# A change to a kernel

A Trainium2 kernel in raw Bass. Each change is traced through the code before it is run; then its result is given, and at the end why.

## The inputs

From the reference program:

~~~python
D_MODEL = 1024
BATCH = 1
SEQ = 1024
DEPTH = 1
DEC_BATCH = 1
DEC_SEQ = 64
PAST_LEN = 512
CHUNK = 64
D_MIX = D_MODEL
D_SSM = D_MIX // 2
D_CONV = D_MIX - D_SSM
SSM_GROUP = 16
N_SSM_GROUPS = D_SSM // SSM_GROUP
SSM_STATE = 64
CONV_WIDTH = 3
CONV_HEADS = 8
D_PROJ = D_SSM + 3 * D_CONV
N_EXPERTS = 64
TOP_K = 6
N_EXPERT_GROUPS = 8
TOPK_GROUPS = 4
D_EXPERT = 256
D_SHARED = D_EXPERT
ROUTED_SCALE = 2.5
MOE_BLOCK = 128
DEEPNORM_ALPHA = (2.0 * DEPTH) ** 0.25
DEEPNORM_BETA = (8.0 * DEPTH) ** -0.25
LN_EPS = 1e-5
RMS_EPS = 1e-6
kernel_name = 'hybrid_s5_shortconv_moe_stream'
~~~

The reference program's inputs, by name, type and shape:

~~~text
x_prompt: float32 [1, 1024, 1024]
x_sample: float32 [1, 64, 1024]
state_ssm_re: float32 [1, 1, 32, 64]
state_ssm_im: float32 [1, 1, 32, 64]
cache_conv: float32 [1, 1, 2, 512]
ln_in_g: float32 [1024]
ln_in_b: float32 [1024]
w_in: float32 [1, 1024, 2048]
lam_re: float32 [1, 32, 64]
lam_im: float32 [1, 32, 64]
log_dt: float32 [1, 32]
ssm_b_re: float32 [1, 32, 64, 16]
ssm_b_im: float32 [1, 32, 64, 16]
ssm_c_re: float32 [1, 32, 16, 64]
ssm_c_im: float32 [1, 32, 16, 64]
ssm_d: float32 [1, 512]
w_glu: float32 [1, 512, 512]
b_glu: float32 [1, 512]
conv_w: float32 [1, 3, 512]
beta_ssm: float32 [1, 512]
beta_conv: float32 [1, 512]
w_out: float32 [1, 1024, 1024]
ln1_g: float32 [1, 1024]
ln1_b: float32 [1, 1024]
w_router: float32 [1, 1024, 64]
router_bias: float32 [1, 64]
w_gate: float32 [1, 64, 1024, 256]
w_up: float32 [1, 64, 1024, 256]
w_down: float32 [1, 64, 256, 1024]
ws_gate: float32 [1, 1024, 256]
ws_up: float32 [1, 1024, 256]
ws_down: float32 [1, 256, 1024]
ln2_g: float32 [1, 1024]
ln2_b: float32 [1, 1024]
~~~

## The kernel

This version passes the check below. Parts that the changes do not touch are left out, as marked.

~~~python
from contextlib import ExitStack
import numpy as np
import concourse.bass as bass
from concourse import mybir
ALU = mybir.AluOpType
ACT = mybir.ActivationFunctionType
F32 = mybir.dt.float32
F32R = mybir.dt.float32r
I32 = mybir.dt.int32
BF16 = mybir.dt.bfloat16
P = 128
D = 1024
KD = D // P
N_PROMPT = 1024
N_SAMPLE = 64
N_TOK = N_PROMPT + N_SAMPLE
N_TILES = (N_TOK + P - 1) // P
LAST_ROWS = N_TOK - (N_TILES - 1) * P
ROWS = N_TILES * P
D_HALF = 512
KH = D_HALF // P
GROUPS = 32
GC = 16
STATE = 64
GT = P // GC
T = 8
NK = N_TOK // T
NKP = N_PROMPT // T
# ... lines 29 to 36 left out
TOK_CHUNKS = [(0, CW), (CW, CW), (2 * CW, N_TOK - 2 * CW)]
# ... lines 38 to 74 left out
def trunk_stage(nc, io, keep, co):
    with ExitStack() as ctx:
# ... lines 77 to 87 left out
        crow = m.sb("crow", [P, KH, P])
        crow_sw = m.sb("crow_sw", [P, KH, P])
# ... lines 90 to 107 left out
        def dup(dst, src, order):
            return [(dst[:, 64 * h:64 * h + 64], src[w]) for h, w in enumerate(order)]
        @block.sync
        def _(sp):
# ... lines 112 to 114 left out
            for k, (src, order) in enumerate((
                    (lr, (0, 1)), (li, (0, 1)), (h0, (0, 1)), (h0, (1, 0)))):
                slot = (0, 1, 3, 4)[k]
                for dst, s in dup(rows[:, slot, :], src, order):
                    sp.dma_start(dst, s).then_inc(s_par, 16)
            with nc.allow_non_contiguous_dma(reason="a column of step sizes"):
# ... lines 121 to 130 left out
        def _(act):
# ... lines 132 to 135 left out
            c_re = io.ssm_c_re[0].rearrange("(m g) c p -> (g c) m p", m=KH)
            c_im = io.ssm_c_im[0].rearrange("(m g) c p -> (g c) m p", m=KH)
# ... lines 138 to 186 left out
        def _(pe):
# ... lines 188 to 194 left out
            for v, src in enumerate((crow, crow_sw)):
                for k in range(KH):
# ... lines 197 to 209 left out
        def _(v):
# ... lines 211 to 302 left out
            tt(tmp[2], ai, lr, ALU.mult)
            link(tt(tmp[3], ar1, li, ALU.mult))
            tt(tmp[0], tmp[0], tmp[1], ALU.add)
            link(tt(tmp[2], tmp[3], tmp[2], ALU.subtract))
            qr, nqi = t[:, 0, :], t[:, 1, :]
            tt(qr, tmp[0], den, ALU.mult)
            link(tt(nqi, tmp[2], den, ALU.mult))
            layer_norm(7)
            sg = co.sign[:, 0:1]
            link(ts(nqi, nqi, sg, None, ALU.mult))
            tt(co.nsi[:, :, :], pi[:, :, :], sg.unsqueeze(2).to_broadcast([P, GROUPS, 9]), ALU.mult)
            tt(co.prs[:, :, :], pr[:, :, :], sg.unsqueeze(2).to_broadcast([P, GROUPS, 9]), ALU.mult)
            link(ts(co.npi[:, :, :], pi[:, :, :], -1.0, None, ALU.mult))
            layer_norm(8)
            v.wait_ge(s_b, 32)
            v.tensor_copy(bsw[0:64, :, :], bs[64:128, :, :])
            link(v.tensor_copy(bsw[64:128, :, :], bs[0:64, :, :]))
            qrb, nqb = bc(qr, 2, GC), bc(nqi, 2, GC)
            tt(tb[:, 0], bs[:, :, :], qrb, ALU.mult)
            link(tt(tb[:, 1], bsw[:, :, :], nqb, ALU.mult))
            link(tt(co.bb[:, :, :], tb[:, 0], tb[:, 1], ALU.add))
            layer_norm(9)
            tt(tb[:, 0], bsw[:, :, :], qrb, ALU.mult)
            link(tt(tb[:, 1], bs[:, :, :], nqb, ALU.mult))
            link(tt(co.bbsw[:, :, :], tb[:, 0], tb[:, 1], ALU.subtract))
            layer_norm(10)
            tt(tmp[0], h0, pr[:, :, 8], ALU.mult)
            link(tt(tmp[1], h0sw, co.nsi[:, :, 8], ALU.mult))
            v.tensor_copy(co.h0[:, :], h0)
            link(tt(co.ah0[:, :], tmp[0], tmp[1], ALU.subtract))
            v.tensor_copy(co.turn[:, 0, :], cos)
            v.tensor_copy(co.turn[:, 1, :], sin)
            v.tensor_copy(co.turn[:, 2, :], mag)
            for k, dst in enumerate((co.cs, co.csw)):
                v.wait_ge(s_part, 2 + k)
                v.tensor_copy(dst[:, :], pso[:, 1 + k, :])
def mixing_stage(nc, io, keep, co):
    with ExitStack() as ctx:
        m = Pools(nc, ctx, "mix")
        RING = 3
        hT = keep.hT
        gT, ycT = keep.gT[:, :, 0:N_TOK], keep.ycT[:, :, 0:N_TOK]
        win = m.sb("win", [P, RING, KD, P])
        v_sb = m.sb("v", [P, N_TOK])
        gb = m.sb("gb", [P, N_TOK])
        cv = m.sb("cv", [P, N_TOK + 4])
        SAMPLE = N_PROMPT + 2
        cacheT = m.sb("cacheT", [P, KH, 2])
        taps = m.sb("taps", [P, KH, 3])
        u = m.sb("u", [P, GT, NK])
        bt = m.sb("bt", [P, GT, P])
        btsw = m.sb("btsw", [P, GT, P])
        bp = m.sb("bp", [P, GT, P])
        c1 = m.sb("c1", [P, GT, (T + 1) * GC])
        c2 = m.sb("c2", [P, GT, T * GC])
        toep = m.sb("toep", [P, GT, P])
        kf = m.sb("kf", [GC, GT, 2 * T, GC])
        dd = m.sb("dd", [GC, GROUPS, GC])
        t1, t2 = m.sb("t1", [P, GT * (T + 1) * GC]), m.sb("t2", [P, GT * (T + 1) * GC])
        cos, sin, dec = (m.sb(n, [P, GT, NK]) for n in ("cos", "sin", "dec"))
        q1, q2 = m.sb("q1", [P, GT * NKP // 2]), m.sb("q2", [P, GT * NKP // 2])
        w, g = m.sb("w", [P, GT, NK]), m.sb("g", [P, GT, NK])
        hc, hs = m.sb("hc", [P, GT, NK]), m.sb("hs", [P, GT, NK])
        y = m.sb("y", [P, GT, NK])
        fin = m.sb("fin", [P, 2, 2, GROUPS])
        swap = m.sb("swap", [P, P])
        fo = m.sb("fo", [GROUPS, 2, P])
        proj = m.ps("proj", [P, 3, 512])
        sb = m.ps("ssm", [P, 4, 512])
        misc = m.ps("misc", [P, 512])
        s_w = [m.sem(f"w{i}") for i in range(RING)]
        s_small, s_const = m.sem("small"), m.sem("const")
        s_proj, s_pact, s_pdve = m.sem("proj"), m.sem("pact"), m.sem("pdve")
        s_uout = [m.sem(f"uout{c}") for c in range(KH)]
        s_uin, s_yout, s_yin = m.sem("uin"), m.sem("yout"), m.sem("yin")
        s_bp, s_bpt, s_bt, s_c, s_k, s_kev, s_kdma, s_toep = (
            m.sem(n) for n in ("bp", "bpt", "bt", "c", "k", "kev", "kdma", "toep"))
        s_tab, s_bu, s_app, s_hch, s_y, s_yev = (m.sem(n) for n in ("tab", "bu", "app", "hch", "y", "yev"))
        s_rot, s_gel = m.sem("rot"), m.sem("gel")
        s_cv, s_gbr, s_conv = m.sem("cv"), m.sem("gbr"), m.sem("conv")
# ... lines 383 to 391 stand in the diff
        for kind, _ in tiles:
            for _ in TOK_CHUNKS:
                if kind == "gc":
                    dve_n += 1
                    emptied.append((s_pdve, dve_n))
                else:
                    act_n += 1
                    emptied.append((s_pact, act_n))
        first = {o: 3 * i for i, o in enumerate(tiles)}
        pact_after = {o: emptied[first[o] + 2][1] for o in tiles}
        @block.sync
        def _(sp):
            def weight(i):
                kind, c = tiles[i]
                if i >= RING:
                    sp.wait_ge(s_proj, 3 * (i - RING) + 3)
                col = (column[kind] + c) * P
                sp.dma_start(win[:, i % RING, :, :],
                             io.w_in[0].rearrange("(k p) n -> p k n", p=P)[:, :, col:col + P]).then_inc(s_w[i % RING], 16)
            sent = [0]
            def weights(n):
                while sent[0] < min(n, len(tiles)):
                    weight(sent[0])
                    sent[0] += 1
            weights(3)
            with nc.allow_non_contiguous_dma(reason="per-channel rows"):
                sp.dma_start(cacheT[:, :, 0], io.cache_conv[0, 0, 0].rearrange("(c p) -> p c", p=P)).then_inc(s_small, 16)
                sp.dma_start(cacheT[:, :, 1], io.cache_conv[0, 0, 1].rearrange("(c p) -> p c", p=P)).then_inc(s_small, 16)
                for k in range(3):
                    sp.dma_start(taps[:, :, k], io.conv_w[0, k].rearrange("(c p) -> p c", p=P)).then_inc(s_small, 16)
            sp.dma_start(dd[:, :, :], io.ssm_d[0].rearrange("(g c) -> g c", c=GC).partition_broadcast(GC)).then_inc(s_small, 16)
            done = 0
            for kind, c in order:
                if kind in column:
                    done += 1
# ... lines 427 to 439 stand in the diff
                                     kf[:, :, T - s:2 * T - s, :]).then_inc(s_toep, 16)
                if kind == "Y":
                    sp.wait_ge(s_yev, 3 * (c + 1))
                    yd = io.yd[c * P:(c + 1) * P, :].rearrange("(g c) (t k) -> t c g k", g=GT, t=T)
                    for s in range(T):
                        sp.dma_start(yd[s], y[GC * s:GC * (s + 1), :, :]).then_inc(s_yout, 16)
                    sp.wait_ge(s_yout, 16 * T * (c + 1))
                    sp.dma_start(gT[:, c, :], io.yd[c * P:(c + 1) * P, :]).then_inc(s_yin, 16)
                weights(done + 3)
            n_out = 0
            sp.wait_ge(s_finc, 2)
            for k, (re, im) in enumerate(((io.out_ssm_re_p, io.out_ssm_im_p), (io.out_ssm_re_s, io.out_ssm_im_s))):
                sp.dma_start(re[0, 0], fo[:, k, 0:STATE]).then_inc(s_out, 16)
                sp.dma_start(im[0, 0], fo[:, k, STATE:P]).then_inc(s_out, 16)
                n_out += 2
            sp.wait_ge(s_out, 16 * n_out)
            sp.wait_ge(s_cvout, 16 * 4 * KH)
            sp.wait_ge(s_yin, 16 * KH)
        @block.scalar
        def _(act):
            n = 0
            for kind, c in order:
                if kind in ("u", "v", "gb"):
                    for (lo, ln) in TOK_CHUNKS:
                        i = first[(kind, c)] + TOK_CHUNKS.index((lo, ln))
                        act.wait_ge(s_proj, i + 1)
                        src = proj[:, i % 3, 0:ln]
                        if kind == "u":
                            dst = gT[:, c, :].rearrange("p (s k) -> p k s", s=T)[:, lo // T:(lo + ln) // T, :]
                            src = src.rearrange("p (k s) -> p k s", s=T)
                        elif kind == "v":
                            dst = v_sb[:, lo:lo + ln]
                            if c and lo == 0:
                                act.wait_ge(s_cv, c)
                        else:
                            dst = gb[:, lo:lo + ln]
# ... lines 476 to 482 stand in the diff
                        act.wait_ge(s_bpt, 2 * c + h + 1)
                        src = sb[:, h, :].rearrange("p (g q) -> p g q", g=4)
                        act.activation(bt[:, 4 * h:4 * h + 4, :], src, ACT.Copy).then_inc(s_bt, 1)
                        act.activation(btsw[:, 4 * h:4 * h + 4, 0:64], src[:, :, 64:128], ACT.Copy).then_inc(s_bt, 1)
                        act.activation(btsw[:, 4 * h:4 * h + 4, 64:128], src[:, :, 0:64], ACT.Copy).then_inc(s_bt, 1)
                if kind == "Y":
                    if c:
                        act.wait_ge(s_yout, 16 * T * c)
                    for j, (g0, gn) in enumerate(TRIPLES):
                        act.wait_ge(s_y, 3 * c + j + 1)
                        act.activation(y[:, g0:g0 + gn, :], sb[:, j, 0:gn * NK].rearrange("p (g k) -> p g k", g=gn),
                                       ACT.Copy).then_inc(s_yev, 1)
        @block.gpsimd
        def _(pool):
            link = chain(pool, s_g)
            def product(outr, outi, ar, ai, br, bi, t):
                link(pool.tensor_tensor(t[0], ar, br, ALU.mult))
                link(pool.tensor_tensor(t[1], ai, bi, ALU.mult))
                link(pool.tensor_tensor(t[2], ar, bi, ALU.mult))
                link(pool.tensor_tensor(t[3], ai, br, ALU.mult))
                link(pool.tensor_tensor(outr, t[0], t[1], ALU.subtract))
                link(pool.tensor_tensor(outi, t[2], t[3], ALU.add))
            def unit(c, s, t):
                link(pool.tensor_tensor(t[0], c, c, ALU.mult))
                link(pool.tensor_tensor(t[1], s, s, ALU.mult))
                link(pool.tensor_tensor(t[2], t[0], t[1], ALU.add))
                link(pool.tensor_scalar(t[2], t[2], -0.5, 1.5, ALU.mult, ALU.add))
                link(pool.tensor_tensor(c, c, t[2], ALU.mult))
                link(pool.tensor_tensor(s, s, t[2], ALU.mult))
            cr, ci, mg = (co.turn[:, k, :] for k in range(3))
            tmp = [q1[:, k * GROUPS:(k + 1) * GROUPS] for k in range(4)]
            for k in range(3):
                link(pool.tensor_tensor(mg, mg, mg, ALU.mult))
                product(cr, ci, cr, ci, cr, ci, tmp)
                unit(cr, ci, tmp)
            link(pool.tensor_copy(co.decay[:, :], mg))
            for lvl in range(7):
                link(pool.tensor_copy(co.er[:, :, lvl], cr))
                link(pool.tensor_scalar(co.eis[:, :, lvl], ci, co.sign[:, 0:1], None, ALU.mult))
                if lvl < 6:
                    product(cr, ci, cr, ci, cr, ci, tmp)
                    unit(cr, ci, tmp)
            link(pool.memset(kf[:, :, :, :], 0.0))
            link(pool.memset(cv[:, 0:2], 0.0))
            link(pool.memset(hc[:, :, 0:1], 0.0))
            link(pool.memset(hs[:, :, 0:1], 0.0))
            link(pool.memset(hs[:, :, NKP:NKP + 1], 0.0))
            link(pool.memset(swap[:, :], 0.0))
            link(pool.affine_select(out=swap[:, :], in_=swap[:, :], compare_op=ALU.not_equal, fill=-1.0,
                                    base=-64, pattern=[[-1, P]], channel_multiplier=1))
            link(pool.affine_select(out=swap[:, :], in_=swap[:, :], compare_op=ALU.not_equal, fill=1.0,
                                    base=64, pattern=[[-1, P]], channel_multiplier=1))
            pool.wait_ge(s_small, 16 * 6)
# ... lines 536 to 543 stand in the diff
                link(pool.memset(sin[:, :, 0:1], 0.0))
                for lvl in range(7):
                    n = 1 << lvl
                    er, ei = bc(co.er[:, gs, lvl], 2, n), bc(co.eis[:, gs, lvl], 2, n)
                    a, b = (t[:, 0:GT * n].rearrange("p (g k) -> p g k", g=GT) for t in (q1, q2))
                    link(pool.tensor_tensor(a, cos[:, :, 0:n], er, ALU.mult))
                    link(pool.tensor_tensor(b, sin[:, :, 0:n], ei, ALU.mult))
                    link(pool.tensor_tensor(cos[:, :, n:2 * n], a, b, ALU.subtract))
                    link(pool.tensor_tensor(a, sin[:, :, 0:n], er, ALU.mult))
                    link(pool.tensor_tensor(b, cos[:, :, 0:n], ei, ALU.mult))
                    link(pool.tensor_tensor(sin[:, :, n:2 * n], a, b, ALU.add))
                link(pool.tensor_copy(cos[:, :, NKP:NK], cos[:, :, 0:NK - NKP]))
                link(pool.tensor_copy(sin[:, :, NKP:NK], sin[:, :, 0:NK - NKP]))
                link(pool.tensor_copy(dec[:, :, :], bc(co.decay[:, gs], 2, NK)))
# ... lines 558 to 570 stand in the diff
            for kind, c in order:
                if kind in column:
                    i = tiles.index((kind, c))
                    pe.wait_ge(s_w[i % RING], 16 * (i // RING + 1))
                    for lo, ln in TOK_CHUNKS:
                        if pn >= 3:
                            pe.wait_ge(*emptied[pn - 3])
                        for k in range(KD):
                            mm = pe.matmul(proj[:, pn % 3, 0:ln], win[:, i % RING, k, :], hT[:, k, lo:lo + ln],
# ... lines 580 to 586 stand in the diff
                    for h in range(2):
# ... lines 588 to 593 stand in the diff
                            gi = 4 * h + q
                            mm = pe.matmul(sb[0:GC, 2 + h, q * P:(q + 1) * P], co.bb[:, GT * c + gi, :],
# ... lines 596 to 605 stand in the diff
                            pe.matmul(sb[:, a, q * NK:(q + 1) * NK], bt[:, g0 + q, :], u[:, g0 + q, :],
                                      start=True, stop=True)
                        for q in range(gn):
                            mm = pe.matmul(sb[:, b, q * NK:(q + 1) * NK], btsw[:, g0 + q, :], u[:, g0 + q, :],
                                           start=True, stop=True)
                        mm.then_inc(s_bu, 1)
                if kind == "Y":
                    pe.wait_ge(s_toep, 16 * T * (c + 1))
                    pe.wait_ge(s_rot, c + 1)
                    for j, (g0, gn) in enumerate(TRIPLES):
                        for q in range(gn):
                            o, gi = sb[:, j, q * NK:(q + 1) * NK], g0 + q
                            pe.matmul(o, toep[:, gi, :], u[:, gi, :], start=True, stop=False)
                            pe.matmul(o, c1[:, gi, GC:(T + 1) * GC], hc[:, gi, :], start=False, stop=False)
                            mm = pe.matmul(o, c2[:, gi, :], hs[:, gi, :], start=False, stop=True)
                        mm.then_inc(s_y, 1)
            pe.wait_ge(s_fin, KH)
            for k in range(2):
                pe.matmul(misc[0:GROUPS, k * P:(k + 1) * P], fin[:, k, 0, :], keep.ident[:, :], start=True, stop=False)
                mm = pe.matmul(misc[0:GROUPS, k * P:(k + 1) * P], fin[:, k, 1, :], swap[:, :], start=False, stop=True)
            mm.then_inc(s_finp, 1)
        @block.vector
        def _(v):
            link = chain(v, s_v)
            tt, ts, stt = v.tensor_tensor, v.tensor_scalar, v.scalar_tensor_tensor
            v.wait_ge(s_small, 16 * 6)
            def coefficients(c):
                gs = slice(GT * c, GT * (c + 1))
                a = t1[:, 0:GT * T * GC].rearrange("p (g s c) -> p g s c", g=GT, s=T)
                b = t2[:, 0:GT * T * GC].rearrange("p (g s c) -> p g s c", g=GT, s=T)
                def shaped(x, n):
                    return x[:, 0:GT * n * GC].rearrange("p (g s c) -> p g s c", g=GT, s=n)
                if c:
                    v.wait_ge(s_bpt, 2 * c)
                tt(a, bc(co.bb[:, gs, :], 2, T), bc(co.pr[:, gs, 0:T][:, :, ::-1], 3, GC), ALU.mult)
                link(tt(b, bc(co.bbsw[:, gs, :], 2, T), bc(co.nsi[:, gs, 0:T][:, :, ::-1], 3, GC), ALU.mult))
                link(tt(bp[:, :, :].rearrange("p g (s c) -> p g s c", c=GC), a, b, ALU.subtract), s_bp)
                if c:
                    v.wait_ge(s_y, 3 * c)
                cs = co.cs[:, P * c:P * (c + 1)].rearrange("p (g c) -> p g c", c=GC)
                csw = co.csw[:, P * c:P * (c + 1)].rearrange("p (g c) -> p g c", c=GC)
                a9, b9 = shaped(t1, T + 1), shaped(t2, T + 1)
                link(tt(a9, bc(cs, 2, T + 1), bc(co.prs[:, gs, :], 3, GC), ALU.mult))
                link(tt(b9, bc(csw, 2, T + 1), bc(co.npi[:, gs, :], 3, GC), ALU.mult))
                link(tt(c1[:, :, :].rearrange("p g (s c) -> p g s c", c=GC), a9, b9, ALU.add))
# ... lines 651 to 656 stand in the diff
                    v.wait_ge(s_toep, 16 * T * c)
                for h in range(2):
                    cp = v.tensor_copy(kf[:, 4 * h:4 * h + 4, T:2 * T, :],
                                       sb[0:GC, 2 + h, :].rearrange("p (g s c) -> p g s c", g=4, s=T))
                cp.then_inc(s_kev, 1)
                v.wait_ge(s_kev, c + 1)
                tt(kf[:, :, T, :], kf[:, :, T, :], dd[:, gs, :], ALU.add).then_inc(s_kdma, 1)
            def scan(c):
                gs = slice(GT * c, GT * (c + 1))
                v.wait_ge(s_tab, c + 1)
                for j, (g0, gn) in enumerate(TRIPLES):
                    a, b = (0, 1) if j % 2 == 0 else (2, 3)
                    v.wait_ge(s_bu, 3 * c + j + 1)
                    x1 = t1[:, g0 * NK:(g0 + gn) * NK].rearrange("p (g k) -> p g k", g=gn)
                    x2 = t2[:, g0 * NK:(g0 + gn) * NK].rearrange("p (g k) -> p g k", g=gn)
                    pa = sb[:, a, 0:gn * NK].rearrange("p (g k) -> p g k", g=gn)
                    pb = sb[:, b, 0:gn * NK].rearrange("p (g k) -> p g k", g=gn)
                    tt(x1, pa, cos[:, g0:g0 + gn, :], ALU.mult)
                    link(tt(x2, pb, sin[:, g0:g0 + gn, :], ALU.mult), s_hch)
                flat = [x[:, 0:GT * NK].rearrange("p (g k) -> p g k", g=GT) for x in (t1, t2)]
                link(tt(w[:, :, :], flat[0], flat[1], ALU.add))
                link(tt(w[:, :, NKP], w[:, :, NKP], co.ah0[:, gs], ALU.add))
                link(v.tensor_tensor_scan(g[:, :, :].rearrange("p g k -> p (g k)"),
                                          dec[:, :, :].rearrange("p g k -> p (g k)"),
                                          w[:, :, :].rearrange("p g k -> p (g k)"), 0.0, ALU.mult, ALU.add))
                if c == 0:
                    v.wait_ge(s_const, 1)
                for dst, tab in ((hc, cos), (hs, sin)):
                    tt(dst[:, :, 1:NKP], g[:, :, 0:NKP - 1], tab[:, :, 0:NKP - 1], ALU.mult)
                    tt(dst[:, :, NKP + 1:NK], g[:, :, NKP:NK - 1], tab[:, :, NKP:NK - 1], ALU.mult)
                for k, last in enumerate((NKP - 1, NK - 1)):
                    tt(fin[:, k, 0, gs], g[:, :, last], cos[:, :, last], ALU.mult)
                    f = tt(fin[:, k, 1, gs], g[:, :, last], sin[:, :, last], ALU.mult)
                link(f, s_app)
                link(v.tensor_copy(hc[:, :, NKP], co.h0[:, gs]), s_rot)
                for k in range(2):
                    f = ts(fin[:, k, 1, gs], fin[:, k, 1, gs], co.sign[:, 0:1], None, ALU.mult)
                link(f, s_fin)
            def gate(c):
                for j, (lo, ln) in enumerate(TOK_CHUNKS):
                    i = first[("gc", c)] + j
                    v.wait_ge(s_proj, i + 1)
                    if j == 0:
                        v.wait_ge(s_pact, pact_after[("v", c)])
                        if c:
                            v.wait_ge(s_cvout, 16 * 4 * c)
                    for a, b, shift in ((lo, min(lo + ln, N_PROMPT), 2), (max(lo, N_PROMPT), lo + ln, 4)):
                        if a < b:
                            mu = tt(cv[:, a + shift:b + shift], proj[:, i % 3, a - lo:b - lo], v_sb[:, a:b], ALU.mult)
                    link(mu, s_pdve)
                link(v.tensor_copy(cv[:, SAMPLE:SAMPLE + 2], cacheT[:, c, :]), s_cv)
            def conv(c):
                v.wait_ge(s_const, 1)
                x = t1[:, 0:N_TOK + 2]
                n = N_TOK + 2
                link(ts(x, cv[:, 0:n], taps[:, c, 0:1], None, ALU.mult))
                link(stt(out=x, in0=cv[:, 1:n + 1], scalar=taps[:, c, 1:2], in1=x, op0=ALU.mult, op1=ALU.add))
                link(stt(out=x, in0=cv[:, 2:n + 2], scalar=taps[:, c, 2:3], in1=x, op0=ALU.mult, op1=ALU.add))
                v.wait_ge(s_pact, pact_after[("gb", c)])
                tt(ycT[:, c, 0:N_PROMPT], t1[:, 0:N_PROMPT], gb[:, 0:N_PROMPT], ALU.mult)
# ... lines 717 to 724 stand in the diff
                if kind == "gb":
                    conv(c)
            v.wait_ge(s_finp, 1)
            v.tensor_copy(fo[:, :, :].rearrange("p a b -> p (a b)"), misc[0:GROUPS, 0:2 * P]).then_inc(s_finc, 2)
def output_stage(nc, io, keep):
    with ExitStack() as ctx:
        m = Pools(nc, ctx, "out")
        w = Names()
        w.out_h, w.out_l = m.sb("wo_h", [P, KD, D], F32R), m.sb("wo_l", [P, KD, D], F32R)
        w.in_h, w.in_l = m.sb("wi_h", [P, KD, 2 * D_EXP], F32R), m.sb("wi_l", [P, KD, 2 * D_EXP], F32R)
        w.dn_h, w.dn_l = m.sb("wd_h", [P, 2, D], F32R), m.sb("wd_l", [P, 2, D], F32R)
        w.rt_h, w.rt_l = m.sb("wr_h", [P, KD, N_EXP], F32R), m.sb("wr_l", [P, KD, N_EXP], F32R)
        w.eps = m.sb("eps", [P, 2])
        w.rr = m.sb("rr", [P, N_TILES, 2])
        gate_stage(nc, io, keep, w)
        project_stage(nc, io, keep, w)
def gate_stage(nc, io, keep, w):
    with ExitStack() as ctx:
        m = Pools(nc, ctx, "glu")
        gT, ycT = keep.gT, keep.ycT
        gn = m.sb("gn", [P, KH, N_TOK])
        w_glu = m.sb("w_glu", [P, KH, D_HALF])
        bglu = m.sb("bglu", [P, KH])
        beta = m.sb("beta", [P, KD])
        sig = m.sb("sig", [P, 2, CW])
        sq = m.sb("sq", [P, 2, CW])
        sqt = keep.scores[:, :, :].rearrange("p t e -> p (t e)")
        raw = m.sb("raw", [P, 3, D])
        ssq = m.sb("ssq", [P, 2, ROWS])
        ones = m.sb("ones", [P, 1])
        pl = m.ps("pl", [P, 4, 512])
        pm = m.ps("pm", [P, 512])
        s_wg, s_small = m.sem("wg"), m.sem("small")
        s_raw = [m.sem(f"raw{k}") for k in range(3)]
        s_const, s_g, s_v = m.sem("const"), m.sem("gch"), m.sem("vch")
        s_gelu, s_glu, s_sig, s_mix, s_sq, s_added = (m.sem(n) for n in ("gelu", "glu", "sig", "mix", "sq", "added"))
        s_ysq, s_ss, s_rt, s_high = (m.sem(n) for n in ("ysq", "ss", "rt", "high"))
        s_low_dve, s_low_pool = m.sem("lowv"), m.sem("lowp")
        block = ctx.enter_context(nc.Block())
        glu = [(ch, mo) for ch in range(len(TOK_CHUNKS)) for mo in range(KH)]
        def added(n):
            return (KH - 1) * (n // KH) + n % KH
        PIECES = [("out", k) for k in range(KD)] + [("rt", 0)] + [("in", k) for k in range(KD // 2)] + [("dn", 0), ("dn", 1)]
        AFTER = [range(0), range(0, 1), range(1, 2), range(2, 4), range(4, 5), range(5, 7), range(7, 8), range(8, 10),
                 range(10, 11), range(11, 12), range(12, 14), range(14, 15)]
        def place(j):
            kind, k = PIECES[j]
            at = raw[:, j % 3, :]
            if kind == "out":
                return at, w.out_h[:, k, :], w.out_l[:, k, :]
            if kind == "dn":
                return at, w.dn_h[:, k, :], w.dn_l[:, k, :]
            if kind == "in":
                pair = slice(2 * k, 2 * k + 2)
                return at.rearrange("p (k n) -> p k n", k=2), w.in_h[:, pair, :], w.in_l[:, pair, :]
            return (at[:, 0:KD * N_EXP].rearrange("p (k n) -> p k n", k=KD), w.rt_h[:, :, :], w.rt_l[:, :, :])
        def loads(j):
            return sum(2 if PIECES[i][0] == "in" else 1 for i in range(j % 3, j + 1, 3))
        @block.sync
        def _(sp):
            sp.dma_start(w_glu[:, :, :], io.w_glu[0].rearrange("(k p) n -> p k n", p=P)).then_inc(s_wg, 16)
            with nc.allow_non_contiguous_dma(reason="per-channel rows"):
                sp.dma_start(bglu[:, :], io.b_glu[0].rearrange("(c p) -> p c", p=P)).then_inc(s_small, 16)
                sp.dma_start(beta[:, 0:KH], io.beta_ssm[0].rearrange("(c p) -> p c", p=P)).then_inc(s_small, 16)
                sp.dma_start(beta[:, KH:KD], io.beta_conv[0].rearrange("(c p) -> p c", p=P)).then_inc(s_small, 16)
            sources = {"out": io.w_out, "dn": io.ws_down}
            for j, (kind, k) in enumerate(PIECES):
                if j >= 3:
                    if PIECES[j - 3][0] == "out":
                        sp.wait_ge(s_low_dve, j - 2)
                    else:
                        sp.wait_ge(s_low_pool, j - 2 - KD)
                at = place(j)[0]
                if kind == "in":
                    for half, src in enumerate((io.ws_gate, io.ws_up)):
                        src = src[0].rearrange("(k p) n -> p k n", p=P)[:, 2 * k:2 * k + 2, :]
                        sp.dma_start(at[:, :, D_EXP * half:D_EXP * (half + 1)], src).then_inc(s_raw[j % 3], 16)
                elif kind == "rt":
                    sp.dma_start(at, io.w_router[0].rearrange("(k p) n -> p k n", p=P)).then_inc(s_raw[j % 3], 16)
                else:
                    sp.dma_start(at, sources[kind][0, k * P:(k + 1) * P, :]).then_inc(s_raw[j % 3], 16)
        @block.scalar
        def _(act):
            act.wait_ge(s_const, 1)
            for c in range(KH):
                act.activation(gn[:, c, :].rearrange("p (k s) -> p s k", s=T),
                               gT[:, c, 0:N_TOK].rearrange("p (s k) -> p s k", s=T),
                               ACT.Gelu_apprx_tanh).then_inc(s_gelu, 1)
            act.wait_ge(s_small, 48)
            def square(n):
# ... lines 815 to 819 left out
                dst = ssq[:, 0, lo:lo + ln] if mo == 0 else sq[:, n % 2, 0:ln]
                act.activation(dst, gT[:, mo, lo:lo + ln], ACT.Square).then_inc(s_sq, 1)
# ... lines 822 to 842 left out
        def _(pool):
            link = chain(pool, s_g)
            link(pool.memset(gT[:, :, N_TOK:], 0.0))
            link(pool.memset(ycT[:, :, N_TOK:], 0.0))
            link(pool.memset(ssq[:, :, N_TOK:], 0.0))
# ... lines 848 to 850 left out
            for lo, ln in TOK_CHUNKS:
                total = ssq[:, 1, lo:lo + ln]
                for c in range(KH):
# ... lines 854 to 863 left out
        def _(pe):
# ... lines 865 to 870 left out
            pe.wait_ge(s_gelu, KH)
            per = CW // P
            for n, (ch, mo) in enumerate(glu):
# ... lines 874 to 876 left out
                for k in range(KH):
                    mm = pe.matmul(pl[:, n % 4, 0:ln], w_glu[:, k, mo * P:(mo + 1) * P],
                                   gn[:, k, lo:lo + ln], start=(k == 0), stop=(k == KH - 1))
                mm.then_inc(s_glu, 1)
                if n == 2 * KH + 1:
                    pe.wait_ge(s_ysq, 1)
                    squares(1, range(N_TILES))
                if mo == 2 and ch:
                    pe.wait_ge(s_added, added(KH * ch - 1))
# ... lines 886 to 889 left out
        def _(v):
# ... lines 891 to 893 left out
            v.wait_ge(s_gelu, KH)
# ... lines 895 to 919 left out
def project_stage(nc, io, keep, w):
    with ExitStack() as ctx:
# ... lines 922 to 956 left out
        def _(act):
            def in_high(i):
                if i >= 2:
                    act.wait_ge(s_po, 2 * (i - 1))
                for part, src in enumerate((gT, ycT)):
                    act.activation(in_h[:, i % 2, KH * part:KH * (part + 1), :], src[:, :, i * P:(i + 1) * P],
# ... lines 963 to 1018 left out
        def _(pe):
# ... lines 1020 to 1026 left out
            def project(i, h):
# ... lines 1028 to 1031 left out
                for part in range(2):
                    ks = slice(KH * part, KH * (part + 1))
                    mm = split_product(po[:, n % 2, part, :], (in_h[:, i % 2, ks, :], in_l[:, i % 2, ks, :]),
                                       (w.out_h[:, ks, :], w.out_l[:, ks, :]), slice(512 * h, 512 * (h + 1)))
# ... lines 1036 to 1052 left out
            def down(i):
# ... lines 1054 to 1058 left out
                for h in range(2):
                    split_product(pt[:, h, :], (hid_h, hid_l), (w.dn_h, w.dn_l),
                                  slice(512 * h, 512 * (h + 1))).then_inc(s_pd, 1)
            def enter(i):
# ... lines 1063 to 1066 left out
                split_product(pm[:, 0:N_EXP], (x_h, x_l), (w.rt_h, w.rt_l), slice(0, N_EXP)).then_inc(s_rl, 1)
                split_product(pg[:, :], (x_h, x_l), (w.in_h, w.in_l), slice(0, 2 * D_EXP)).then_inc(s_pg, 1)
# ... lines 1069 to 1082 left out
        def _(v):
            link = chain(v, s_v)
            tt, stt = v.tensor_tensor, v.scalar_tensor_tensor
            def in_low(i):
                for part, src in enumerate((gT, ycT)):
                    ks = slice(KH * part, KH * (part + 1))
# ... lines 1089 to 1092 left out
            def total(i, h):
                n = 2 * i + h
                cols = slice(512 * h, 512 * (h + 1))
# ... lines 1096 to 1130 left out
            def add_shared(i):
                v.wait_ge(s_tok[i % 3], 16 * (i // 3 + 1))
                for h in range(2):
                    cols = slice(512 * h, 512 * (h + 1))
# ... lines 1135 to 1154 left out
def routing_stage(nc, io, keep, rt):
    with ExitStack() as ctx:
        m = Pools(nc, ctx, "route")
        NT, NE, NG = N_TILES, N_EXP, N_EGRP
# ... lines 1159 to 1162 left out
        gs = m.sb("gs", [P, NT, NG])
# ... lines 1164 to 1238 left out
        def _(v):
# ... lines 1240 to 1250 left out
            link(tt(gs[:, :, :], g8[:, :, :, 0], g8[:, :, :, 1], ALU.add))
            other, own = bc(gs[:, :, :], 2, NG), bc(gs[:, :, :], 3, NG)
# ... lines 1253 to 1333 left out
def expert_stage(nc, io, keep, rt):
    with ExitStack() as ctx:
# ... lines 1336 to 1471 left out
        def _(pool):
            bound = pool.to_reg(N_TOK - 1)
# ... lines 1474 to 1523 left out
        def _(pe):
# ... lines 1525 to 1531 left out
            def up(n, par):
# ... lines 1533 to 1536 left out
                split_product(p_gu[:, par, :], (x_h[:, par], x_l[:, par]), (up_h[:, par], up_l[:, par]),
                              slice(0, 2 * D_EXP)).then_inc(up_done, 1)
            def down(n, par):
# ... lines 1540 to 1544 left out
                for h in range(2):
                    mm = split_product(p_dn[:, h, :], (hid_h[:, par], hid_l[:, par]), (dn_h[:, par], dn_l[:, par]),
                                       slice(512 * h, 512 * (h + 1)))
# ... lines 1548 to 1730 left out
def build(nc, args):
    io = Names()
    io.x_prompt, io.x_sample, io.state_ssm_re = args["x_prompt"], args["x_sample"], args["state_ssm_re"]
    io.state_ssm_im, io.cache_conv, io.ln_in_g = args["state_ssm_im"], args["cache_conv"], args["ln_in_g"]
    io.ln_in_b, io.w_in, io.lam_re = args["ln_in_b"], args["w_in"], args["lam_re"]
    io.lam_im, io.log_dt, io.ssm_b_re = args["lam_im"], args["log_dt"], args["ssm_b_re"]
    io.ssm_b_im, io.ssm_c_re, io.ssm_c_im = args["ssm_b_im"], args["ssm_c_re"], args["ssm_c_im"]
    io.ssm_d, io.w_glu, io.b_glu = args["ssm_d"], args["w_glu"], args["b_glu"]
    io.conv_w, io.beta_ssm, io.beta_conv = args["conv_w"], args["beta_ssm"], args["beta_conv"]
    io.w_out, io.ln1_g, io.ln1_b = args["w_out"], args["ln1_g"], args["ln1_b"]
    io.w_router, io.router_bias, io.w_gate = args["w_router"], args["router_bias"], args["w_gate"]
    io.w_up, io.w_down, io.ws_gate = args["w_up"], args["w_down"], args["ws_gate"]
    io.ws_up, io.ws_down, io.ln2_g = args["ws_up"], args["ws_down"], args["ln2_g"]
    io.ln2_b, io.out_y_p, io.out_y_s = args["ln2_b"], args["out_y_p"], args["out_y_s"]
    io.out_ssm_re_p, io.out_ssm_im_p, io.out_conv_p = args["out_ssm_re_p"], args["out_ssm_im_p"], args["out_conv_p"]
    io.out_ssm_re_s, io.out_ssm_im_s, io.out_conv_s = args["out_ssm_re_s"], args["out_ssm_im_s"], args["out_conv_s"]
    def dram(name, shape):
        return nc.dram_tensor(name, shape, F32, kind="Internal").ap()
    io.resid = dram("resid", (ROWS, D))
    io.ud = dram("ud", (D_HALF, N_TOK))
    io.yd = dram("yd", (D_HALF, N_TOK))
    io.tok = dram("tok", (ROWS, D))
    io.acc = dram("acc", (ROWS, D))
    with ExitStack() as ctx:
# ... lines 1755 to 1758 left out
        with ExitStack() as half:
            h = Pools(nc, half, "keep")
            keep.gT = h.sb("gT", [P, KH, ROWS])
            keep.ycT = h.sb("ycT", [P, KH, ROWS])
            with ExitStack() as first:
                f = Pools(nc, first, "co")
                keep.hT = f.sb("hT", [P, KD, N_TOK])
# ... lines 1766 to 1774 left out
                co.cs = f.sb("cs", [P, KH * P])
                co.csw = f.sb("csw", [P, KH * P])
# ... lines 1777 to 1802 left out
_OUTS = [("out_y_p", (1, 1024, 1024)), ("out_y_s", (1, 64, 1024)),
         ("out_ssm_re_p", (1, 1, 32, 64)), ("out_ssm_im_p", (1, 1, 32, 64)), ("out_conv_p", (1, 1, 2, 512)),
         ("out_ssm_re_s", (1, 1, 32, 64)), ("out_ssm_im_s", (1, 1, 32, 64)), ("out_conv_s", (1, 1, 2, 512))]
def kernel(**inputs):
# ... lines 1807 to 1812 left out
    for name in _INS:
        a = _np.ascontiguousarray(inputs[name])
        arrays[f"in_{name}_dram"] = a
        args[name] = nc.dram_tensor(f"in_{name}_dram", a.shape, _mybir.dt.from_np(a.dtype), kind="ExternalInput").ap()
    for name, shape in _OUTS:
        args[name] = nc.dram_tensor(f"{name}_dram", shape, _mybir.dt.from_np(_np.dtype("float32")),
                                    kind="ExternalOutput").ap()
# ... lines 1820 to 1822 left out
~~~

## The check

Each version is built for the chip and then run in the instruction-level simulator with its race detector on. The run must end, and the outputs must be finite and agree with the reference within bounds. A version can fail by a data race, a semaphore race, a deadlock, NaN or inf, wrong values, a read of memory that it has not written, or a refusal by the build. The simulator fills memory that was never written with NaN and refuses most reads of bytes that still belong to an earlier tile. The race detector takes semaphore waits and drains, with what follows from them, as order. Queue order serves between TensorE's matmuls and transposes, except in the row-tile case below; on another engine it does not order a compute instruction's write after an earlier compute instruction's read, whatever the distance. It also counts as data races, when nothing orders them, two engines on one PSUM bank and 32-partition quadrant, reads included; two matmuls from different row tiles of one tiling mode into one bank and quadrant; and two Pool instructions in which different Q7 cores both read or both write the same 16 partitions, the cores being counted from each operand's start partition. A wait on an engine's compute instruction covers its earlier compute instructions. Most reads of SBUF or PSUM bytes last written under another tensor's name are refused, padding included.

## Change 1, to the kernel above

~~~diff
--- before.py
+++ after.py
@@ -383,9 +383,10 @@
         s_cvout, s_fin, s_finp, s_finc, s_out = m.sem("cvout"), m.sem("fin"), m.sem("finp"), m.sem("finc"), m.sem("out")
         s_v, s_g, s_cvr = m.sem("vch"), m.sem("gch"), m.sem("cvr")
         block = ctx.enter_context(nc.Block())
-        order = [("u", 0), ("u", 1), ("S", 0), ("u", 2), ("Y", 0), ("S", 1), ("u", 3), ("v", 0), ("Y", 1), ("S", 2),
-                 ("gc", 0), ("gb", 0), ("v", 1), ("Y", 2), ("S", 3), ("gc", 1), ("gb", 1), ("v", 2), ("Y", 3),
-                 ("gc", 2), ("gb", 2), ("v", 3), ("gc", 3), ("gb", 3)]
+        order = [("u", 0), ("u", 1), ("u", 2), ("T", 0), ("u", 3), ("S", 0), ("v", 0), ("gc", 0), ("Y", 0),
+                 ("T", 1), ("gb", 0), ("S", 1), ("v", 1), ("gc", 1), ("Y", 1),
+                 ("T", 2), ("gb", 1), ("S", 2), ("v", 2), ("gc", 2), ("Y", 2),
+                 ("T", 3), ("gb", 2), ("S", 3), ("v", 3), ("gc", 3), ("Y", 3), ("gb", 3)]
         column = {"u": 0, "gb": KH, "gc": 2 * KH, "v": 3 * KH}
         tiles = [o for o in order if o[0] in column]
         emptied, act_n, dve_n = [], 0, 0
@@ -427,13 +428,14 @@
                 if kind == "u":
                     sp.wait_ge(s_pact, pact_after[("u", c)])
                     sp.dma_start(io.ud[c * P:(c + 1) * P, :], gT[:, c, :]).then_inc(s_uout[c], 16)
-                if kind == "S":
+                if kind == "T":
                     sp.wait_ge(s_uout[c], 16)
                     if c:
                         sp.wait_ge(s_y, 3 * c)
                     ud = io.ud[c * P:(c + 1) * P, :].rearrange("(g c) (s k) -> s c g k", g=GT, s=T)
                     for s in range(T):
                         sp.dma_start(u[GC * s:GC * (s + 1), :, :], ud[s]).then_inc(s_uin, 16)
+                if kind == "S":
                     sp.wait_ge(s_kdma, c + 1)
                     for s in range(T):
                         sp.dma_start(toep[GC * s:GC * (s + 1), :, :].rearrange("p g (t c) -> p g t c", c=GC),
@@ -476,7 +478,7 @@
                             if c and lo == 0:
                                 act.wait_ge(s_conv, c)
                         act.activation(dst, src, ACT.Copy).then_inc(s_pact, 1)
-                if kind == "S":
+                if kind == "T":
                     if c:
                         act.wait_ge(s_bu, 3 * c)
                     for h in range(2):
@@ -536,8 +538,17 @@
             pool.tensor_tensor(dd[:, :, :], dd[:, :, :], bc(keep.ident[0:GC, 0:GC], 1, GROUPS),
                                ALU.mult).then_inc(s_const, 1)
             pool.wait_ge(s_const, 1)
+            def new_cache(c):
+                pool.wait_ge(s_cv, c + 1)
+                with nc.allow_non_contiguous_dma(reason="a few columns"):
+                    for dst, col in ((io.out_conv_p, N_PROMPT), (io.out_conv_s, N_TOK + 2)):
+                        for k in range(2):
+                            pool.dma_start(dst[0, 0, k, c * P:(c + 1) * P].rearrange("(p a) -> p a", a=1),
+                                           cv[:, col + k:col + k + 1]).then_inc(s_cvout, 16)
             for c in range(KH):
                 gs = slice(GT * c, GT * (c + 1))
+                if c >= 2:
+                    new_cache(c - 2)
                 if c:
                     pool.wait_ge(s_app, c)
                 link(pool.memset(cos[:, :, 0:1], 1.0))
@@ -558,13 +569,8 @@
                 link(pool.memset(dec[:, :, 0:1], 0.0))
                 pool.memset(dec[:, :, NKP:NKP + 1], 0.0).then_inc(s_tab, 1)
                 pool.wait_ge(s_tab, c + 1)
-            with nc.allow_non_contiguous_dma(reason="a few columns"):
-                for c in range(KH):
-                    pool.wait_ge(s_cv, c + 1)
-                    for dst, col in ((io.out_conv_p, N_PROMPT), (io.out_conv_s, N_TOK + 2)):
-                        for k in range(2):
-                            pool.dma_start(dst[0, 0, k, c * P:(c + 1) * P].rearrange("(p a) -> p a", a=1),
-                                           cv[:, col + k:col + k + 1]).then_inc(s_cvout, 16)
+            new_cache(KH - 2)
+            new_cache(KH - 1)
         @block.tensor
         def _(pe):
             pn = 0
@@ -580,7 +586,7 @@
                                            start=(k == 0), stop=(k == KD - 1))
                         mm.then_inc(s_proj, 1)
                         pn += 1
-                if kind == "S":
+                if kind == "T":
                     pe.wait_ge(s_bp, c + 1)
                     if c:
                         pe.wait_ge(s_yev, 3 * c)
@@ -588,6 +594,7 @@
                         for q in range(4):
                             tr = pe.transpose(sb[:, h, q * P:(q + 1) * P], bp[:, 4 * h + q, :], keep.ident[:, :])
                         tr.then_inc(s_bpt, 1)
+                if kind == "S":
                     pe.wait_ge(s_c, c + 1)
                     for h in range(2):
                         for q in range(4):
@@ -596,10 +603,11 @@
                                            c1[:, gi, 0:T * GC], start=True, stop=True)
                     mm.then_inc(s_k, 1)
                     pe.wait_ge(s_bt, 6 * (c + 1))
-                    pe.wait_ge(s_kev, c + 1)
                     pe.wait_ge(s_uin, 16 * T * (c + 1))
                     for j, (g0, gn) in enumerate(TRIPLES):
                         a, b = (0, 1) if j % 2 == 0 else (2, 3)
+                        if j == 1:
+                            pe.wait_ge(s_kev, c + 1)
                         if j == 2:
                             pe.wait_ge(s_hch, 3 * c + 1)
                         for q in range(gn):
@@ -651,6 +659,8 @@
                 tt(a, bc(cs, 2, T), bc(co.npi[:, gs, 1:], 3, GC), ALU.mult)
                 link(tt(b, bc(csw, 2, T), bc(co.prs[:, gs, 1:], 3, GC), ALU.mult))
                 link(tt(c2[:, :, :].rearrange("p g (s c) -> p g s c", c=GC), a, b, ALU.subtract), s_c)
+            def lags(c):
+                gs = slice(GT * c, GT * (c + 1))
                 v.wait_ge(s_k, c + 1)
                 v.wait_ge(s_const, 1)
                 if c:
@@ -717,8 +727,10 @@
                 link(tt(ycT[:, c, N_PROMPT:N_TOK], t1[:, SAMPLE:SAMPLE + N_SAMPLE], gb[:, N_PROMPT:N_TOK],
                         ALU.mult), s_conv)
             for kind, c in order:
+                if kind == "T":
+                    coefficients(c)
                 if kind == "S":
-                    coefficients(c)
+                    lags(c)
                     scan(c)
                 if kind == "gc":
                     gate(c)
~~~

### Trace

1. Hunks in order.
- `order`: new event kind "T"; tiles become u0 u1 u2 u3 v0 gc0 gb0 v1 gc1 gb1 v2 gc2 gb2 v3 gc3 gb3. It drives five engines, the `win` ring, the `proj` banks and the `emptied` counts.
- SP: the `u` load moves to T; the `toep` load stays in S.
- ACT: the `bt`/`btsw` evacuation moves to T.
- Pool: cache stores become `new_cache(c)`, called for 0 and 1 at the head of table trips 2 and 3, and for 2 and 3 after the loop; `s_cv`, `s_cvout`, `cv`.
- PE: transposes (sb banks 0, 1) go to T; lag matmuls (banks 2, 3) stay in S; the `s_kev` wait moves from before the triples to j == 1.
- DVE: `coefficients` is split; the tail becomes `lags(c)`, and T calls the first part.

2. Lookups and names. `column` has no "T", so `tiles` holds 16 entries and `first`, `pact_after` and `emptied` follow the new order. ACT and DVE increment in that order: v0 takes `s_pact` 13 to 15, and gc0 takes `s_pdve` 1 to 3. T and S activations increment `s_bt`, not `s_pact`. `lags` uses `gs` in `dd[:, gs, :]` and redefines it; `a` and `b` are not used there. Names close.

3. Banks 0 and 1. T(c) runs `pe.wait_ge(s_yev, 3 * c)`, so Y(c-1) is evacuated. Could scan(c-1), j = 2, still read them? Y(c-1) began with `pe.wait_ge(s_rot, c)`, signalled after that scan's reads. Within S(c), triple 0 overwrites the transposes after `pe.wait_ge(s_bt, 6 * (c + 1))`, which is 6 evacuations per T: 6, 12, 18, 24. Triple 2 waits `s_hch` 3c+1, the second product of triple 0, whose completion covers the first. Closed.

4. Banks 2 and 3 with the later `s_kev` wait. Lag matmuls write `sb[0:GC, 2 + h, ...]`; DVE copies both halves to `kf`, and the second copy raises `s_kev`. Triple 0 uses (0, 1), so PE can write there while DVE reads 2 and 3: different banks, hence no collision by the Trainium skill's page on PSUM. Triple 1 uses (2, 3) and now has `if j == 1: pe.wait_ge(s_kev, c + 1)`. Before S(c), bank 2 was emptied by Y(c-1) under `s_yev`, and bank 3 was last read by scan(c-1), behind `s_rot`. ACT reading 0 and 1 during lag matmuls on 2 and 3 also shares no bank. Closed.

5. Is `u` replaced too early? SP at T(c) waits `s_uout[c]` and, for c > 0, `s_y` 3c, the end of Y(c-1), the last reader. The new load cannot mix its increments with the old: PE waited `s_uin` 128·c in S(c-1), long before `s_y` 3c. For c = 0 the store of u0 precedes T0 in SP order and is awaited. `toep` is rewritten in S(c), after that same T(c) wait on `s_y`; `kf` is rewritten only after `v.wait_ge(s_toep, 16 * T * c)`. Closed.

6. `bp`, `bt`, `c1`, `c2`, `hc`, `hs`. `coefficients(c)` waits `s_bpt` 2c before the new `bp`, and `s_y` 3c before the new `c1`/`c2`. ACT at T(c) waits `s_bu` 3c before overwriting `bt`. Scan(c) overwrites `hc`, read by Y(c-1); the `s_y` wait is now in T(c), still earlier on DVE, so it covers that write. Closed.

7. conv(c-1) now sits between `coefficients(c)` and `lags(c)`, and both use `t1`. Does a write follow an unfinished read? Every intermediate in `coefficients` ends in a link, the last with `s_c`. The definition of `chain` is left out; the counts asked elsewhere (`s_hch` 3c+1, `s_cv` c+1) fit one increment per link, and the back-to-back dependent uses show that it orders its engine. conv's last product carries `s_conv` through link, covering the earlier `ycT` product. `lags` does not touch `t1`, and nothing in `bp`, `c1` or `c2` is touched by conv. Closed.

8. Pool and the single `cv` buffer. gate(1) waits `s_cvout` 64. Pool trip 0 gives `s_tab` 1; trip 1 waits `s_app` 1 from scan(0), then gives `s_tab` 2; trip 2 starts with `new_cache(0)`, waiting `s_cv` 1 from gate(0). DVE order is scan0, gate0, coefficients1, conv0, scan1, gate1, so scan1 needs only `s_tab` 2, and gate1 gets its 64. Middle: gate(2) needs 128 from `new_cache(1)` at trip 3, which needs `s_cv` 2 and trip 2, itself needing `s_app` 2; all precede gate(2), since scan(2) needs only `s_tab` 3. Last: gate(3) needs 192 from `new_cache(2)` after trip 3, which needs `s_app` 3 and `s_cv` 3; scan(3) needs `s_tab` 4, which precedes it on Pool. No cycle.

9. Can the `s_cvout` increments mix? Stores of cache c start after `s_cv` c+1, which follows gate(c), which waited for 64c. So only four DMAs are ever counted together and the full 64 is awaited. The columns 1024 to 1025 and 1090 to 1091 lie in the 1092-wide `cv`. conv(c) reads `cv` before gate(c+1): gb0 at position 10 against gc1 at 13, gb1 at 16 against gc2 at 19, gb2 at 22 against gc3 at 25. Clean.

10. Deadlock over weights and `proj`. weight(i) waits `s_proj` 3(i-3)+3.
- u0 loads weight 3 at 3; u1 weight 4 at 6; u2 weight 5 at 9; u3 weight 6 (gb0) at 12. SP then waits `s_kdma` 1 in S0: PE S0 gives `s_k`, DVE `lags(0)` answers.
- v0: weight 7 at 15; gc0: weight 8 at 18, then Y0 on `s_yev`. PE reaches gc0 with weights 4 and 5 already loaded.
- gb0: weight 9 at 21. PE must pass T1, needing `s_bp` 2 and `s_yev` 3, neither of which needs SP beyond toep 0. gb0's `proj` slot is emptied by gate0, which precedes conv0 on DVE.
- gb2 asks for weight 15 at 39; later events load nothing.
Each wait names earlier work.

11. ACT and DVE against PE. ACT handles T0 before u3; PE transposes T0 before u3, so u3's `emptied` entries (u2 chunks) come first. ACT at v1 waits `s_cv` 1, gate0; at gb1 it waits `s_conv` 1, conv0, which needs only gb0's evacuation. PE gb1 waits gate1, which needs v1 and gc1, both before Y1. Last trip: gb3's slots wait for gate3, after scan3 and v3; Y3 precedes it on PE and needs `s_toep` 512 from SP's S3. The tail then waits `s_fin` 4. Closed.

12. gT reuse: Y(c) reloads `gT[:, c, :]` after SP's own T(c) wait on `s_uout[c]`, so the store has finished reading. `y` is refilled after `s_yout` 128c. Nothing here changes shapes, allocations or operand types, so no new build constraint appears.

13. Weighing: no fault came out of the bank, buffer, semaphore or wait-cycle traces. The riskiest new overlap is PE's triple 0 running while DVE still copies the lag kernels; banks 0/1 against 2/3 and the moved `pe.wait_ge(s_kev, c + 1)` at j == 1 close it. The next riskiest is the Pool cache store ahead of the tables, closed by step 8. The forecast is a pass.

Verdict before the run: it passes the check (chance of passing: 91 in 100).

### Result

The version passed the check.

## Why change 1 passed

A near version deadlocked:

~~~text
DeadlockException: Deadlock detected!
simulate(): machine quiescent with 24 timeline(s) still parked — deadlock:
  core 0 I-1546: parked on SemWait { wait: SyncWait { sync_type: semaphore, id: 125, ant_name: Some("mix_app"), wait_mode: sem_ge_imm, wait_value: Some(3), wait_reg: None }, receive_overhead_ns: 35 }
  core 0 I-2045: parked on SemWait { wait: SyncWait { sync_type: semaphore, id: 115, ant_name: Some("mix_bp"), wait_mode: sem_ge_imm, wait_value: Some(3), wait_reg: None }, receive_overhead_ns: 12 }
[cut]
~~~

From that version to this one:

~~~diff
--- before.py
+++ after.py
@@ -539,6 +539,15 @@
                                ALU.mult).then_inc(s_const, 1)
             pool.wait_ge(s_const, 1)
+            def new_cache(c):
+                pool.wait_ge(s_cv, c + 1)
+                with nc.allow_non_contiguous_dma(reason="a few columns"):
+                    for dst, col in ((io.out_conv_p, N_PROMPT), (io.out_conv_s, N_TOK + 2)):
+                        for k in range(2):
+                            pool.dma_start(dst[0, 0, k, c * P:(c + 1) * P].rearrange("(p a) -> p a", a=1),
+                                           cv[:, col + k:col + k + 1]).then_inc(s_cvout, 16)
             for c in range(KH):
                 gs = slice(GT * c, GT * (c + 1))
+                if c >= 2:
+                    new_cache(c - 2)
                 if c:
                     pool.wait_ge(s_app, c)
@@ -561,11 +570,6 @@
                 pool.memset(dec[:, :, NKP:NKP + 1], 0.0).then_inc(s_tab, 1)
                 pool.wait_ge(s_tab, c + 1)
-            with nc.allow_non_contiguous_dma(reason="a few columns"):
-                for c in range(KH):
-                    pool.wait_ge(s_cv, c + 1)
-                    for dst, col in ((io.out_conv_p, N_PROMPT), (io.out_conv_s, N_TOK + 2)):
-                        for k in range(2):
-                            pool.dma_start(dst[0, 0, k, c * P:(c + 1) * P].rearrange("(p a) -> p a", a=1),
-                                           cv[:, col + k:col + k + 1]).then_inc(s_cvout, 16)
+            new_cache(KH - 2)
+            new_cache(KH - 1)
         @block.tensor
         def _(pe):
~~~

The order puts gate(1) ahead of scan(2), and that is where the version could most easily have stalled. On DVE the sequence is scan(1), gate(1), coefficients(2), conv(1), lags(2), scan(2). `gate(1)` executes `v.wait_ge(s_cvout, 16 * 4 * c)`, that is 64, which only Pool's four cache stores of c = 0 supply.

In the near version those stores stood after the whole table loop. Pool's trip 3 first executes `pool.wait_ge(s_app, c)` with c = 3, and scan(2) gives that third increment only after gate(1). Pool waited for DVE and DVE for Pool.

The message fits. I-1546 is parked on "mix_app" at 3, Pool's trip 3. I-2045 is parked on "mix_bp" at 3, likely PE at T(2), because coefficients(2) stands behind gate(1) on DVE. The DVE wait itself is cut from the message, so its place is likely.

The passing version has `if c >= 2: new_cache(c - 2)` ahead of the `s_app` wait. Trip 2 needs `s_cv` 1 from gate(0) and then issues the stores, so `s_cvout` can reach 64 without anything queued behind gate(1). Trip 3 serves gate(2), and `new_cache(KH - 2)` serves gate(3).

In the original kernel ("S", 3) preceded ("gc", 1), so its late stores closed no cycle. The rule, that a wait must not depend on work queued behind it, comes from the code.

On a chip. No chip run of this version is shown, and a pass in the simulator leaves that open.

The trace in hindsight. The forecast was right. Step 8 decided it: it traced the Pool trips against gates 1, 2 and 3 and found no cycle. Step 13 still ranked PE's triple 0 above the cache stores, which the near version shows to be the riskier place.

Step 7, "Every intermediate in `coefficients` ends in a link": the first product of two pairs is a plain `tt(a, ...)`, covered by the linked product after it. Step 8, "scan1 needs only `s_tab` 2" and "scan(2) needs only `s_tab` 3": scan also waits `s_bu`, 4 to 6 and 7 to 9. Step 11, conv0 "needs only gb0's evacuation": conv also waits `s_const` 1. Step 1, `order` "drives five engines": four engines walk it, as Pool loops over `range(KH)`. Step 2, "T and S activations": after the change ACT has none for S. None alters the outcome.

Step 7 rested on the left-out `chain`; the pass supports its reading for this run.

To carry over. When a change reorders events on one engine, check each wait on another engine's increments against everything queued before those increments there, as with Pool's cache stores behind the table loop's `s_app` waits.
